# A change to a kernel

A Trainium2 kernel in raw Bass. Each change is traced through the code before it is run; then its result is given, and at the end why.

## The inputs

From the reference program:

~~~python
D_MODEL = 1024
BATCH = 1
SEQ = 128
DEPTH = 1
DEC_BATCH = 1
DEC_SEQ = 256
PAST_LEN = 128
GRID_W = 64
EPS = 1e-6
N_MOD = 6
A_HEADS = 8
A_HEAD_DIM = 64
A_V_DIM = 2 * A_HEAD_DIM
A_QK_W = A_HEADS * 2 * A_HEAD_DIM
A_V_W = A_HEADS * A_V_DIM
Q_BLOCK = 128
ROPE_BASE = 10000.0
S_INNER = 2 * D_MODEL
S_HEADDIM = 64
S_HEADS = S_INNER // S_HEADDIM
S_GROUPS = 4
S_HPG = S_HEADS // S_GROUPS
S_STATE = 128
S_CONV = 3
S_CHUNK = 128
S_CONV_CH = S_INNER + 2 * S_GROUPS * S_STATE
N_EXPERTS = 16
EC_FACTOR = 2
D_FF = 2 * D_MODEL
IN_SIZES = (A_QK_W, A_QK_W, A_V_W, S_INNER, S_CONV_CH, 2 * S_HEADS, 2 * D_MODEL)
IN_SPLIT = tuple(sum(IN_SIZES[:i + 1]) for i in range(len(IN_SIZES) - 1))
IN_WIDTH = sum(IN_SIZES)
kernel_name = 'hybrid_diffattn_ssd_ec_diffusion_step'
~~~

The reference program's inputs, by name, type and shape:

~~~text
x_prompt: float32 [1, 128, 1024]
x_sample: float32 [1, 256, 1024]
cache_k: float32 [1, 1, 128, 8, 128]
cache_v: float32 [1, 1, 128, 8, 128]
state_ssd: float32 [1, 1, 2, 32, 64, 128]
c: float32 [1, 1024]
c_ctx: float32 [1024]
w_ada: float32 [1, 1024, 6144]
b_ada: float32 [1, 6144]
g_pre_mix: float32 [1, 1024]
g_post_mix: float32 [1, 1024]
g_pre_ffn: float32 [1, 1024]
g_post_ffn: float32 [1, 1024]
w_in: float32 [1, 1024, 10304]
lam_q1: float32 [1, 64]
lam_k1: float32 [1, 64]
lam_q2: float32 [1, 64]
lam_k2: float32 [1, 64]
w_subln: float32 [1, 128]
conv_w: float32 [1, 3, 3072]
conv_b: float32 [1, 3072]
dt_bias: float32 [1, 2, 32]
a_log: float32 [1, 2, 32]
d_skip: float32 [1, 32]
w_ssd_norm: float32 [1, 2048]
w_o_attn: float32 [1, 1024, 1024]
w_o_ssd: float32 [1, 2048, 1024]
w_out: float32 [1, 1024, 1024]
w_router: float32 [1, 1024, 16]
w_gate: float32 [1, 16, 1024, 2048]
w_up: float32 [1, 16, 1024, 2048]
w_down: float32 [1, 16, 2048, 1024]
~~~

## The kernel

This version passes the check below. Parts that the changes do not touch are left out, as marked.

~~~python
import math
from contextlib import ExitStack
import numpy as np
import concourse.bass as bass
from concourse import mybir
F32 = mybir.dt.float32
U32 = mybir.dt.uint32
ALU = mybir.AluOpType
ACT = mybir.ActivationFunctionType
AX = mybir.AxisListType
P = 128
NT = 3
NTOK = NT * P
D = 1024
KT = D // P
EPS = 1e-6
CW = 512
A_HEADS, A_HD, A_VD = 8, 64, 128
S_INNER, S_HEADS, S_HD, S_GROUPS, S_STATE = 2048, 32, 64, 4, 128
# ... lines 20 to 30 left out
FF_SLOTS = 6
C_ID, C_ON, C_TF, C_TB, C_COS, C_SIN, C_IO, C_END = 0, 128, 256, 384, 512, 768, 1024, 1026
HEAD_ORDER = np.arange(P).reshape(2, 2, 2, A_HD // 4).transpose(0, 2, 1, 3).reshape(P)
ADA_ORDER = (0, 2, 1, 3, 4, 5, 6, 7, 8, 9, 10, 11)
V_A, V_B, V_DT, V_AL, V_DS, V_END = 0, 96, 209, 273, 337, 369
def mixer_chunks():
    todo = [(("ada", n), "w_ada", ADA_ORDER[n] * CW, 0, slot) for n, slot in enumerate("abde")]
    ring = [(("x", 4), "w_in", B0, 0), (("x", 5), "w_in", C0, 0)]
# ... lines 39 to 46 stand in the diff
        return ("ada", n), "w_ada", ADA_ORDER[n] * CW, 0, slot
    todo += [w_in("v", 0, 2), w_in("v", 1, 3), w_in("q", 0, 0), w_in("k", 0, 1), w_in("ga", 0, 2), ada(4), ada(5)]
    todo += [w_in("q", 1, 0), ada(6), w_in("k", 1, 1), ada(7), w_in("ga", 1, 2), ada(8), ada(9)]
    todo += [(("o_attn", 0), "w_o_attn", 0, 0, 0), ada(10)]
    todo += [(("out", 0), "w_out", 0, 0, 2), (("o_attn", 1), "w_o_attn", CW, 0, 3), (("out", 1), "w_out", CW, 0, 1)]
    todo += [ada(11, "c")]
    return todo
MIXER_CHUNKS = mixer_chunks()
# ... lines 55 to 73 left out
def lay_out_weights(inputs):
# ... lines 75 to 82 left out
    for e in range(NE):
        for c in range(EC):
# ... lines 85 to 93 left out
            elif c < 8:
                block = (gate, up)[u % 2][e][:, u // 2 * D + q * CW:u // 2 * D + (q + 1) * CW]
            elif not e:
# ... lines 97 to 108 left out
    half, nf = A_HD // 2, A_HD // 4
# ... lines 110 to 121 left out
class Count:
    def __init__(self, eng, sem):
        self.eng, self.sem, self.n = eng, sem, 0
    def do(self, ins):
        self.n += 1
        return ins.then_inc(self.sem, 1)
    def settle(self):
        self.eng.wait_ge(self.sem, self.n)
def build(nc, t_in, t_out, consts, scratch):
    ctx = ExitStack()
    with ctx:
        arena = ctx.enter_context(nc.sbuf_tensor("arena", [P, 53184], F32))
        psum = ctx.enter_context(nc.psum_tensor("psum", [P, 8, 512], F32))
        sems = {}
        def sem(name):
            if name not in sems:
                sems[name] = ctx.enter_context(nc.semaphore(name))
            return sems[name]
        def at(kib, *shape):
            n = int(np.prod(shape))
            off = int(kib * 256)
            assert off + n <= 53184, (kib, shape)
            v = arena[:, off:off + n]
            if len(shape) == 1:
                return v
            names = "abcd"[:len(shape)]
            return v.rearrange(f"p ({' '.join(names)}) -> p {' '.join(names)}",
                               **{k: s for k, s in zip(names[1:], shape[1:])})
        slots = [at(16 * s, KT, CW) for s in range(FF_SLOTS)]
# ... lines 151 to 171 left out
        free_after_ssd = sm[0]
# ... lines 173 to 179 left out
        mergedT = at(122, KT, NTOK)
        x_cm = at(32, KT, NTOK)
        rdiag = at(44, NT, P)
        cond_t = at(45.5, 32)
        x_sq = at(46, KT, NTOK)
        x_sum = at(60, NTOK)
        raw2 = at(32, 2, PAD + 2)
# ... lines 187 to 203 stand in the diff
        csT = at(152.25, 2, NT, P)
# ... lines 205 to 210 stand in the diff
        oTa = at(178, A_HEADS, NTOK)
        gaT = at(190, KT, NTOK)
        rope_raw = at(64, 2, 2 * P)
        rope_tmp = at(66, 2 * P)
        rope_partner = at(67, 2, 2 * P)
        prob = at(71, 2, 2, NTOK)
        amix = at(77, 2, NTOK)
# ... lines 218 to 220 left out
        proj_tmp = at(86, 2, NTOK)
# ... lines 222 to 224 left out
        wr, wr_scaled = at(free_after_ssd, KT, NE), at(free_after_ssd + 0.5, 2, KT, NE)
        wr_shift, wr_bias = at(free_after_ssd + 1.5, 2, KT, NE), at(free_after_ssd + 2.5, 2, NE)
        l_bias = at(free_after_ssd + 2.625, 2, NE)
        lg, affin = at(free_after_ssd + 2.75, NT, NE), at(free_after_ssd + 3, NT, NE)
        l_max, l_sum = at(free_after_ssd + 3.25, 4), at(free_after_ssd + 3.375, 4)
        affT = at(free_after_ssd + 3.5, NTOK)
# ... lines 231 to 257 left out
        weight_slot = {0: slots[0], 1: slots[1], 2: slots[2], 3: slots[3], "a": slots[4], "b": at(134, KT, CW),
# ... lines 259 to 262 left out
        chunk_no = {c[0]: n for n, c in enumerate(MIXER_CHUNKS)}
        chunk_slot = [c[4] for c in MIXER_CHUNKS]
        slot_load = [chunk_slot[:n].count(s_) for n, s_ in enumerate(chunk_slot)]
        last_in_slot = [max([m for m in range(n) if chunk_slot[m] == s_], default=None) for n, s_ in enumerate(chunk_slot)]
        AT = {}
        units = [(g, t) for g in range(S_GROUPS) for t in range(NT)]
# ... lines 269 to 274 left out
        NA = len(pairs)
# ... lines 276 to 311 left out
        def _(pe):
            n_p, n_x, n_f, n_t = [0], [0], [0], [0]
            x_ring = [4, 4, 0]
            AT["chunk_end"] = {}
            def p_written():
                pe.wait_ge(sem("p_free"), n_p[0])
            def x_written():
                pe.wait_ge(sem("x_free"), n_x[0])
            def p_bank(k=1):
                n = n_p[0]
                n_p[0] += k
                if n + k > 4:
                    pe.wait_ge(sem("p_free"), n + k - 4)
                return psum[:, n % 4] if k == 1 else None
            def p_done(mm):
                mm.then_inc(sem("p_ready"), 1)
# ... lines 328 to 332 left out
                    pe.wait_ge(sem("x_free"), n - size + 1)
# ... lines 334 to 337 left out
            def x_done(mm):
                mm.then_inc(sem("x_ready"), 1)
            def chunk(*key):
                n = chunk_no[key]
                slot = chunk_slot[n]
                pe.wait_ge(sem(f"w_in_slot{slot}"), 16 * (slot_load[n] + 1))
                return weight_slot[slot]
            def chunk_used(key, signal="p_ready", value=None):
                AT["chunk_end"][chunk_no[key]] = (signal, n_p[0] if value is None else value)
# ... lines 347 to 412 left out
            def first_tile(ct, half):
                w = weight_slot[0]
                if not half:
                    pe.wait_ge(sem("p_free"), first_n + ct - 3)
# ... lines 417 to 424 left out
            pe.wait_ge(sem("w_in_slot0"), 16)
# ... lines 426 to 453 left out
            pe.wait_ge(sem("p_free"), dt_at)
# ... lines 455 to 501 left out
            def back_to_cm(u):
                pe.wait_ge(sem("yn_ready"), u + 1)
                transposes([y1[:, u % 2, c * P:(c + 1) * P] for c in range(4)])
                cm_at.append(n_x[0])
            cm_at = []
            for u, (g, t) in enumerate(units):
# ... lines 508 to 513 left out
                if u + 1 < len(units):
                    inner_products(u + 1)
                side(second)
                if t == 0:
                    for d in range(2):
                        pe.wait_ge(sem("xdec_ready"), 4 * g + d + 1)
                        pe.wait_ge(sem("x_free"), btm_at)
                        b = x_bank()
                        mm = pe.matmul(b[:, :], BTM[:, 0, g * P:(g + 1) * P], xdec[:, d, :], start=True, stop=True)
                        x_done(mm)
                        AT.setdefault("st", []).append(n_x[0])
                if t == 1:
                    for d in range(2):
                        pe.wait_ge(sem("xdec_ready"), 4 * g + 2 + d + 1)
                        b = x_bank()
                        mm = pe.matmul(b[:, :], BTM[:, 1 + d, g * P:(g + 1) * P], xdec[:, d, :],
                                       start=True, stop=True)
                        x_done(mm)
                    hT1_at = n_x[0]
                for item in others:
                    side(item)
                if u:
                    back_to_cm(u - 1)
                pe.wait_ge(sem("m_ready"), u + 1)
                b = x_bank()
                AT.setdefault("y", []).append(n_x[0])
                for h in range(S_HPG):
                    o = b[:, h * S_HD:(h + 1) * S_HD]
                    xh = xTM[:, t, h * S_HD:(h + 1) * S_HD]
                    mm = pe.matmul(o, mbuf[:, u % 2, h, :], xh, start=True, stop=True)
                x_done(mm)
                if t:
                    if t == 1:
                        pe.wait_ge(sem("x_free"), hT1_at)
                        for d in range(2):
                            pe.wait_ge(sem(f"h0_in_d{d}_{g % 2}"), 16 * (g // 2 + 1))
                    for d in range(2):
                        fresh = (t == 1) == (d == 0)
                        b = x_bank()
                        mm = pe.matmul(b[:, :], BC[:, 4 + g, TOK[t]:TOK[t] + P],
# ... lines 554 to 581 stand in the diff
                    pe.wait_ge(sem("f_free"), n_f[0])
                n_f[0] += 1
                b = psum[:, 4]
                if kind == "ada":
                    ada(n, b).then_inc(sem("f_ready"), 1)
                    chunk_used((kind, n), "f_ready", n_f[0])
                    ada_at.append(("f_free", n_f[0]))
                else:
                    key = (kind, n // 4)
                    w = chunk(*key)
# ... lines 592 to 595 left out
                    if n % 4 == 3:
                        chunk_used(key, "f_ready", n_f[0])
                if kind in ("q", "k"):
                    ropes.append(n_f[0])
                    AT["qk_last"] = n_f[0]
            ropes = []
            x_ring_is(5, 3)
# ... lines 603 to 608 stand in the diff
                    fill(("q", "k")[t], 0)
            AT["v"] = n_p[0]
            assert n_p[0] % 2 == 0
            AT["attn"] = n_p[0]
            pe.wait_ge(sem("p_free"), AT["v"])
            pe.wait_ge(sem("rope_done"), 2)
            aT_at, o_at = [], []
            def key_blocks(t):
                return [(0, 0)] if t == 0 else [(b_, b_ + 1) for b_ in range(3)]
            def scores(i):
                h, t = pairs[i]
                k0, kn = (0, P) if t == 0 else (P, NTOK)
                n = n_p[0]
                AT.setdefault("scores", []).append(n)
                if t == 1:
                    pe.wait_ge(sem("rope_done"), 2 * h + 2)
                p_bank(2)
                for m in range(2):
                    r = slice(m * A_HD, (m + 1) * A_HD)
                    mm = pe.matmul(psum[:, (n + m) % 4, 0:kn], qT[r, h, t * P:(t + 1) * P],
                                   kT[r, h, k0:k0 + kn], start=True, stop=True)
                    p_done(mm)
            def out_of_attn(ct, ks):
                w = chunk("o_attn", ct // 4)
                for k in ks:
                    mm = pe.matmul(psum[:, o_bank[ct], 0:NTOK], w[:, k, ct % 4 * P:(ct % 4 + 1) * P], oTa[:, k, :],
# ... lines 635 to 640 left out
            for i in range(NA + 2):
# ... lines 642 to 645 left out
                if 1 <= i <= NA:
# ... lines 647 to 649 left out
                    aT_at.append(n_x[0])
                if i in middle:
                    fill(*middle[i])
                if i == NA:
                    AT["attn_end"] = n_p[0]
                if i >= NA:
                    ct = i - NA
                    n = n_p[0]
                    p_bank()
                    o_bank[ct] = n % 4
                    pe.wait_ge(sem("x_free"), o_at[NA - 4])
                    out_of_attn(ct, range(KT - 1))
                if 1 <= i <= NA:
                    h, t = pairs[i - 1]
                    pe.wait_ge(sem("x_free"), aT_at[i - 1])
# ... lines 665 to 701 left out
            pe.wait_ge(sem("merged_ready"), 2 * KT)
# ... lines 703 to 711 left out
                        pe.wait_ge(sem("x_free"), x2_at[t, k // 4])
# ... lines 713 to 787 left out
            pe.wait_ge(sem("p_free"), n_p[0] - 1)
            first_half_at = n_x[0]
            pe.wait_ge(sem("x_free"), first_half_at)
# ... lines 791 to 825 left out
            def combine(g, half):
# ... lines 827 to 832 left out
                for n, t in enumerate(TILES):
                    bank = combine_banks(g)[half][n]
# ... lines 835 to 840 left out
            def first_expert():
# ... lines 842 to 848 left out
                for c in range(EC):
# ... lines 850 to 865 left out
                    if c < 8:
                        j, up = c // 2, c % 2
                        bank, src, k0 = 2 * up + j % 2, x_in, 0
                        if not up:
                            pe.wait_ge(sem("h_done"), j + 1)
                    else:
                        j, up = (c - 8) // 2, c % 2
                        bank, src, k0 = 5 + j, hT, KT * up
# ... lines 874 to 970 left out
            def into_last_hidden(up):
                e = NE - 1
                w = unit(6 * e + 3 + up)
                for k in range(KT):
# ... lines 975 to 978 left out
                    for q in range(2):
                        mm = pe.matmul(psum[HALF * q:HALF * (q + 1), hidden_banks(e, 1)[up], :], xe[:, k, :],
# ... lines 981 to 1019 left out
        def _(sp):
            sp.dma_start(x_cm.rearrange("p k n -> p (k n)"), t_in["x_cm"]).then_inc(sem("x_in"), 16)
            sp.dma_start(vecs, t_in["vectors"]).then_inc(sem("vec_in"), 16)
            def used(*key):
                name, value = AT["chunk_end"][chunk_no[key]]
                sp.wait_ge(sem(name), value)
            def load_first(half, name):
                sp.dma_start(slots[0][:, 4 * half:4 * half + 4].rearrange("p k n -> p (k n)"),
                             mixer_w[chunk_no["x", 4], :, 4 * half * CW:4 * (half + 1) * CW]).then_inc(sem(name), 16)
            for n in range(NM - 1):
                slot, m = chunk_slot[n], last_in_slot[n]
                if n == chunk_no["ada", 2]:
                    load_first(0, "w_in_slot0")
# ... lines 1033 to 1040 stand in the diff
                sp.dma_start(weight_slot[slot].rearrange("p k n -> p (k n)"), mixer_w[n]).then_inc(sem(f"w_in_slot{slot}"), 16)
                if n == chunk_no["x", 5]:
                    sp.dma_start(lam_in.rearrange("p a d -> p (a d)"), t_in["lam"]).then_inc(sem("lam_in"), 16)
                    sp.dma_start(dt_w.rearrange("p k n -> p (k n)"), dt_cols).then_inc(sem("dtw_in"), 16)
                    sp.dma_start(cst[:, C_TF:C_END], consts[:, C_TF:C_END]).then_inc(sem("const_rest"), 16)
            def load(n, s):
                sp.dma_start(slots[s].rearrange("p k n -> p (k n)"), expert_w[n // EC, n % EC // 2, :, n % 2])\
                  .then_inc(sem(f"ff_slot{s}"), 16)
            def load_early(c, dst, k0, n=None):
                n_ = dst.shape[1]
                n = c if n is None else n
                sp.dma_start(dst.rearrange("p k n -> p (k n)"), expert_w[n // EC, n % EC // 2, :, n % 2, k0 * CW:(k0 + n_) * CW])\
                  .then_inc(sem(f"ff_early{c}"), 16)
            def chunk_used_up(c):
                if c >= 8 and c % 2:
                    sp.wait_ge(sem(f"d_ready{(c - 8) // 2}"), 1)
                elif c % 2:
                    sp.wait_ge(sem("gu_ready"), c // 2 + 1)
                else:
                    sp.wait_ge(sem("ff_used"), c // 2 + 1)
            def unit_used_up(m):
                e, u = divmod(m, 6)
                if e == NE - 1 and u == 2:
                    sp.wait_ge(sem("down_half"), e)
                elif u < 4:
                    sp.wait_ge(sem("up_ready" if u % 2 else "gate_ready"), 2 * e - 1 + u // 2)
                else:
                    sp.wait_ge(sem("down_ready" if u == 5 else "down_half"), e)
            used("o_attn", 0)
            load(1, 0)
            sp.wait_ge(sem("x_ready"), AT["aT_last"])
# ... lines 1072 to 1074 left out
            sp.wait_ge(sem("attn_over"), 1)
            load(6, 5)
            sp.dma_start(early_7.rearrange("p k n -> p (k n)"), mixer_w[NM - 1]).then_inc(sem("w_in_slotc"), 16)
# ... lines 1078 to 1083 left out
            sp.wait_ge(sem("xnew_ready"), 6)
# ... lines 1085 to 1089 left out
            sp.wait_ge(sem("x_free"), AT["routed"])
# ... lines 1091 to 1106 left out
            for m in range(FIRST_PAIR, 6 * NE):
                p, _ = pair_place(m)
                unit_used_up(m - 3)
                if m < 6 * NE - 3:
                    sp.dma_start(slot_pairs[p], expert_w[m // 6, m % 6]).then_inc(sem(f"ff_pair{p}"), 16)
# ... lines 1112 to 1122 left out
            for n, t in enumerate(TILES[:2]):
                sp.wait_ge(sem("out_ready"), n + 1)
                sp.dma_start(t_out["xs"][0, (t - 1) * P:t * P, :], x[:, t, :]).then_inc(sem("x_stored"), 16)
            for h in range(2):
                sp.wait_ge(sem("out_ready"), NT + h)
                sp.dma_start(t_out["xp"][0][:, h * CW:(h + 1) * CW], x[:, 0, h * CW:(h + 1) * CW]).then_inc(sem("x_stored"), 16)
            sp.wait_ge(sem("x_stored"), 16 * (NT + 1))
        n_store = [0]
        @block.gpsimd
        def _(pool):
            pool.memset(stat[:, 40:43], -0.5).then_inc(sem("pool_const"), 1)
            pool.wait_ge(sem("pool_const"), 1)
            def power(out, src, waits):
                pool.wait_ge(sem(waits[0]), waits[1])
                pool.tensor_tensor(out, src, stat[:, 40:41], ALU.pow).then_inc(sem("pow_done"), 1)
            def store(dst, src, waits):
                pool.wait_ge(sem(waits[0]), waits[1])
                n_store[0] += 1
                pool.dma_start(dst, src).then_inc(sem("stored"), 16)
            pool.wait_ge(sem("ms_ready"), 1)
            pool.tensor_tensor(stat[:, 0:3], stat[:, 4:7], stat[:, 40:43], ALU.pow).then_inc(sem("rstd_ready"), 1)
            pool.wait_ge(sem("x_free"), AT["csT"])
            pool.dma_start(scratch.rearrange("d t h l -> h d t l"), csT[0:32]).then_inc(sem("csT_out"), 16)
            pool.wait_ge(sem("csT_out"), 16)
            def load_cs(n):
                g, t = units[n // 2]
# ... lines 1149 to 1153 left out
            def load_h0(g):
                for d in range(2):
                    pool.dma_start(h0T[:, g % 2, d, :], t_in["h0_cm"][d, g]).then_inc(sem(f"h0_in_d{d}_{g % 2}"), 16)
# ... lines 1157 to 1161 left out
            def product(u):
                pool.wait_ge(sem("w_ready"), u + 1)
                pool.wait_ge(sem("e_ready"), u + 1)
                if u >= 2:
                    pool.wait_ge(sem("x_ready"), AT["y"][u - 2])
                pool.tensor_tensor(mbuf[:, u % 2], ebuf[:, 2 * (u % 2)], ebuf[:, 2 * (u % 2) + 1], ALU.mult)\
                    .then_inc(sem("m_ready"), 1)
                if u + 2 < len(units):
# ... lines 1170 to 1172 left out
            for u, (g, t) in enumerate(units):
                if u:
                    y_power(u - 1)
                if t == 0:
                    if g + 1 < S_GROUPS:
                        load_h0(g + 1)
                    for d in range(2):
                        store(t_out["state"][d, g], st_out[:, d], ("x_free", AT["st"][2 * g + d]))
# ... lines 1181 to 1186 stand in the diff
            store(t_out["v"][0, 0].rearrange("s h d -> s (h d)"), vT[:, 0, :], ("p_free", AT["v"]))
            for i in range(NA - 5):
                power(stat[:, 12 + i % 4:13 + i % 4], stat[:, 16 + i % 4:17 + i % 4], ("oms_ready", i + 1))
            for p0 in range(0, P, 16):
                d0 = int(HEAD_ORDER[p0])
                store(t_out["k"][d0:d0 + 16], kT[p0:p0 + 16, :, 0:P], ("f_free", AT["qk_last"]))
            for i in range(NA - 5, NA):
                power(stat[:, 12 + i % 4:13 + i % 4], stat[:, 16 + i % 4:17 + i % 4], ("oms_ready", i + 1))
            pool.wait_ge(sem("p_ready"), AT["scores"][-1])
# ... lines 1196 to 1201 left out
            pool.wait_ge(sem("x_ready"), AT["routed"])
# ... lines 1203 to 1211 left out
        def _(act):
            n_p, n_t, n_c = [0], [0], [0]
            use_of_conv = []
            def p_take():
                n = n_p[0]
                n_p[0] += 1
                act.wait_ge(sem("p_ready"), n + 1)
                return psum[:, n % 4]
            def p_free(ins):
                return ins.then_inc(sem("p_free"), 1)
# ... lines 1222 to 1227 left out
            act.activation(cond_t[:, 0:16], vec_a[:, 80:96], ACT.Tanh, scale=0.5).then_inc(sem("cond_t"), 1)
# ... lines 1229 to 1231 left out
            def ada(j):
                b = p_take()
                if j >= 2:
                    act.wait_ge(sem("x_ready"), AT["ada_x"][j - 2])
                p_free(act.activation(mod_rows[:, j % 2, :], b[:, :], ACT.Copy))
# ... lines 1237 to 1243 left out
            def conv_in(i, ch):
# ... lines 1245 to 1250 left out
                act.wait_ge(sem("p_free"), n_p[0])
# ... lines 1252 to 1262 left out
            def z_tanh(g, t, n):
                act.wait_ge(sem("p_free"), n)
                t_write()
                act.activation(th, zs2[:, g % 2, t, :], ACT.Tanh).then_inc(sem("t_ready"), 1)
# ... lines 1267 to 1288 left out
            for q in range(2):
                rows = slice(64 * q, 64 * q + 64)
                b = p_take()
                p_free(act.activation(dtT[rows], b[rows, 0:NTOK], ACT.Copy))
# ... lines 1293 to 1304 left out
            def distances(u):
                g, t = units[u]
                for d in range(2):
                    n = 2 * u + d
                    act.wait_ge(sem(f"cs_in{n % 4}"), 16 * (n // 4 + 1))
                    for h in range(S_HPG):
                        e_ = ebuf[:, n % 4, h, :]
                        last = act.activation(e_, e_, ACT.Identity, scale=-1.0,
                                              bias=cs[:, t, 32 * d + 8 * g + h:32 * d + 8 * g + h + 1])
                    last.then_inc(sem("d_ready"), 1)
            def decays(u):
                g, t = units[u]
                act.wait_ge(sem("far_ready"), u + 1)
                e_ = ebuf[:, 2 * (u % 2)].rearrange("p h l -> p (h l)")
                act.activation(e_, e_, ACT.Exp, scale=-1.0).then_inc(sem("e_ready"), 1)
                act.wait_ge(sem("x_free"), AT["cb"][u])
                for h in range(S_HPG):
                    last = act.activation(ebuf[:, 2 * (u % 2) + 1, h, :], cbm[:, u % 2, 0, :], ACT.Copy,
                                          scale=dt[:, t, 8 * g + h:8 * g + h + 1])
# ... lines 1324 to 1326 left out
            decays(0)
            items([("z", 0, 2)])
            distances(1)
            for u, (g, t) in enumerate(units):
                if u + 1 < len(units):
                    decays(u + 1)
                items(beside(g, t))
                if u + 2 < len(units):
# ... lines 1335 to 1347 stand in the diff
                act.wait_ge(sem("f_ready"), n_f[0])
                b = psum[:, 4]
                if kind in ("q", "k"):
                    i = n_rope[0]
                    n_rope[0] += 1
                    if i >= 2:
                        act.wait_ge(sem("rope_done"), i - 1)
                    act.activation((qT if kind == "q" else kT)[:, n, 0:P], b[:, 0:P], ACT.Copy)
                    act.activation(rope_raw[:, i % 2, :], b[:, P:NTOK], ACT.Copy).then_inc(sem("f_free"), 1)
                    act.wait_ge(sem("f_free"), n_f[0])
                    for p0 in range(0, P, 32):
                        p1 = p0 ^ 32
                        last = act.activation(rope_partner[p0:p0 + 32, i % 2, :], rope_raw[p1:p1 + 32, i % 2, :], ACT.Copy)
                    last.then_inc(sem("partner_ready"), 1)
                    return
                elif kind == "ga":
                    last = act.activation(gaT[:, n, :], b[:, 0:NTOK], ACT.Tanh, scale=0.5)
                else:
                    act.wait_ge(sem("x_ready"), AT["ada_x"][n - 2])
                    last = act.activation(mod_rows[:, n % 2, :], b[:, :], ACT.Copy)
                last.then_inc(sem("f_free"), 1)
            act.wait_ge(sem("merged_ready"), KT)
            for j in range(2):
                for t in range(NT):
                    b = p_take()
                    vb = 0 if t == 0 else t + 1
                    p_free(act.activation(vT[:, vb, j * CW:(j + 1) * CW], b[:, :], ACT.Copy))
                    if j and t < 2:
                        filled(("q", "k")[t], 0)
            def exps(i):
# ... lines 1378 to 1381 left out
                for m in range(2):
                    b = p_take()
                    p_free(act.activation(prob[:, i % 2, m, 0:kn], b[:, 0:kn], ACT.Exp, scale=A_HD ** -0.5,
# ... lines 1385 to 1393 left out
            for i in range(KT):
                b = p_take()
                if i >= 2:
                    act.wait_ge(sem("merged_ready"), KT + i - 1)
                p_free(act.activation(proj_tmp[:, i % 2, :], b[:, 0:NTOK], ACT.Copy, scale=0.5))
            def y_square(t, j):
                if t != TILES[0]:
                    act.wait_ge(sem("p_free"), n_p[0] - 1)
                b = p_take()
# ... lines 1403 to 1413 left out
            act.wait_ge(sem("x_free"), AT["oTa"])
# ... lines 1415 to 1440 left out
            def diagonals(n):
# ... lines 1442 to 1444 left out
                for q in range(4):
                    act.activation(diag[:, n % 2, q, :], ident, ACT.Copy,
                                   scale=gpost[:, KT + 4 * j + q, cnd:cnd + 1]).then_inc(sem("diag2_ready"), 1)
# ... lines 1448 to 1454 left out
            for j in range(4):
                act.wait_ge(sem("gu_ready"), j + 1)
                act.wait_ge(sem("h_done"), j + 1)
                act.activation(sg[:, j % 2, :], psum[:, j % 2, 0:2 * P], ACT.Silu).then_inc(sem("sg_ready"), 1)
# ... lines 1459 to 1462 left out
            for e in range(1, NE):
# ... lines 1464 to 1466 left out
                for u in range(2):
# ... lines 1468 to 1470 left out
                    act.activation(sg_wide, psum[:, hidden_banks(e, u)[0], :], ACT.Silu).then_inc(sem("sg_wide_ready"), 1)
# ... lines 1472 to 1487 left out
        def _(dve):
            c = Count(dve, sem("dve_step"))
            n_x, n_t, n_c = [0], [0], [0]
            x_ring = [4, 4, 0]
            z_at = {}
            def x_take():
                n = n_x[0]
                n_x[0] += 1
                dve.wait_ge(sem("x_ready"), n + 1)
# ... lines 1497 to 1499 left out
                return ins.then_inc(sem("x_free"), 1)
            def link(ins):
                c.do(ins)
                c.settle()
            def x_settle():
                dve.wait_ge(sem("x_free"), n_x[0])
# ... lines 1506 to 1566 left out
            dve.wait_ge(sem("x_ready"), n_x[0])
# ... lines 1568 to 1636 left out
            dve.wait_ge(sem("x_ready"), n_x[0])
            dve.tensor_tensor(tmp_a, t_tot, cs, ALU.subtract).then_inc(sem("cs_ready"), 1)
# ... lines 1639 to 1689 left out
            for u, (g, t) in enumerate(units):
                hd = slice(S_HPG * g, S_HPG * (g + 1))
                if t == 0:
                    for tt in range(NT):
                        b = x_take()
                        x_free(dve.tensor_copy(xTM[:, tt, :], b[:, :]))
# ... lines 1696 to 1698 left out
                if t == 1:
                    masked(u + 1)
                    for d in range(2):
# ... lines 1702 to 1704 left out
                        link(dve.tensor_tensor(hT1[:, d].rearrange("p (h e) -> p h e", e=S_HD),
                                               h0T[:, g % 2, d].rearrange("p (h e) -> p h e", e=S_HD),
                                               wide(e_tot[:, tt, 32 * d + 8 * g:32 * d + 8 * g + 8], S_HD), ALU.mult))
                        x_free(dve.tensor_tensor(hT1[:, d], hT1[:, d], b[:, :], ALU.add))
                if u + 1 < len(units):
# ... lines 1710 to 1712 left out
                if t != 1 and u + 1 < len(units):
# ... lines 1714 to 1716 left out
                if u + 1 < len(units):
                    weights(u + 1)
                if t == 0:
                    for d in range(2):
# ... lines 1721 to 1723 left out
                        x_free(dve.tensor_copy(st_out[:, d, :], b[:, :]))
# ... lines 1725 to 1729 left out
                yv = y1[:, u % 2, :]
                yh = yv.rearrange("p (h e) -> p h e", e=S_HD)
                link(dve.tensor_tensor(yh, xTM[:, t].rearrange("p (h e) -> p h e", e=S_HD), wide(d_skip[:, hd], S_HD), ALU.mult))
# ... lines 1733 to 1735 left out
                if t:
                    for d in range(2):
                        b = x_take()
                        x_free(dve.tensor_tensor(ytmp.rearrange("p (h e) -> p h e", e=S_HD),
# ... lines 1740 to 1742 left out
                        link(dve.tensor_tensor(yv, yv, ytmp, ALU.add))
                dve.wait_ge(sem("t_used"), z_at[g, t])
                dve.tensor_tensor(yv, yv, zs2[:, g % 2, t, :], ALU.mult).then_inc(sem("y_ready"), 1)
            mean_square(len(units) - 1)
            rstd_of(len(units) - 1)
            o_out(len(units) - 1)
            dve.wait_ge(sem("stored"), 32 * S_GROUPS)
# ... lines 1750 to 1759 stand in the diff
                i = n_rope[0]
                n_rope[0] += 1
                dst = qT[:, h, P:NTOK] if kind == "q" else kT[:, h, 2 * P:4 * P]
                dve.wait_ge(sem("partner_ready"), i + 1)
                c.do(dve.tensor_tensor(dst, rope_raw[:, i % 2, :], cos_t, ALU.mult))
                c.do(dve.tensor_tensor(rope_tmp, rope_partner[:, i % 2, :], sin_t, ALU.mult))
                c.settle()
                dve.tensor_tensor(dst, dst, rope_tmp, ALU.add).then_inc(sem("rope_done"), 1)
# ... lines 1768 to 1770 left out
            def row_maxima(i):
                n = AT["scores"][i]
                dve.wait_ge(sem("p_ready"), n + 2)
                b0 = n % 4
                link(dve.tensor_reduce(row_max[:, i % 2, :], psum[:, b0:b0 + 2, 0:keys(i)], AX.X, ALU.max))
                dve.tensor_scalar(neg_max[:, i % 2, :], row_max[:, i % 2, :], -(A_HD ** -0.5), None, ALU.mult)\
                   .then_inc(sem("nmax_ready"), 1)
            def mix(j):
                n = keys(j)
                dve.wait_ge(sem("p_free"), AT["scores"][j] + 2)
                link(dve.reciprocal(inv_sum[:, j % 2, :], row_sum[:, j % 2, :]))
                c.do(dve.tensor_tensor(inv_sum[:, j % 2, 1:2], inv_sum[:, j % 2, 1:2], lam_t[:, 4:5], ALU.mult))
                link(dve.tensor_scalar(amix[:, j % 2, 0:n], prob[:, j % 2, 0, 0:n], inv_sum[:, j % 2, 0:1], None, ALU.mult))
# ... lines 1784 to 1788 left out
            for i in range(NA + 2):
# ... lines 1790 to 1797 left out
                if 1 <= i <= NA:
# ... lines 1799 to 1804 left out
                    dve.tensor_tensor_reduce(out=o_junk, in0=o_sb[:, j % 4, :], in1=o_sb[:, j % 4, :],
                                             scale=1.0 / A_VD, scalar=EPS, op0=ALU.mult, op1=ALU.add,
# ... lines 1807 to 1835 left out
            def merge(i):
                dve.wait_ge(sem("p_free"), AT["attn_end"] + i + 1)
                tv = proj_tmp[:, i % 2, :]
                link(dve.scalar_tensor_tensor(tv, gaT[:, i, :], 1.0, tv, ALU.add, ALU.mult))
                dve.tensor_tensor(mergedT[:, i, :], mergedT[:, i, :], tv, ALU.add).then_inc(sem("merged_ready"), 1)
# ... lines 1841 to 1853 left out
            dve.wait_ge(sem("merged_ready"), 2 * KT)
# ... lines 1855 to 1857 left out
            def gated(t, j):
                n = 2 * TILES.index(t) + j
                at_ = AT["w_out"][n]
                dve.wait_ge(sem("p_free"), at_)
# ... lines 1862 to 1864 left out
            def y_mean(t):
                m = TILES.index(t)
                dve.wait_ge(sem("p_free"), AT["w_out"][2 * m + 1])
# ... lines 1868 to 1883 left out
            def logits(t):
# ... lines 1885 to 1889 left out
                dve.tensor_scalar(lg[:, t, :], lg[:, t, :], l_max[:, t:t + 1], None, ALU.subtract).then_inc(sem("lgm_ready"), 1)
# ... lines 1891 to 2007 left out
            def combined(g, half):
                for n, t in enumerate(TILES):
                    dve.wait_ge(sem("comb_ready"), 6 * g + 3 * half + n + 1)
                    acc = y[:, t, half * CW:(half + 1) * CW]
                    bank = psum[:, combine_banks(g)[half][n], :]
                    if g == 0:
                        dve.tensor_copy(acc, bank).then_inc(sem("comb_done"), 1)
                    else:
                        dve.tensor_tensor(acc, acc, bank, ALU.add).then_inc(sem("comb_done"), 1)
            def first_hidden_to_cm(j):
                dve.wait_ge(sem("hT_psum"), j + 1)
                dve.tensor_copy(hT[:, 4 * j:4 * j + 4, :].rearrange("p (q a) s -> p a q s", a=2),
                                psum[:, 4, 0:2 * P].rearrange("p (a q s) -> p a q s", a=2, q=2)).then_inc(sem("hT_done"), 1)
# ... lines 2021 to 2118 left out
~~~

## The check

Each version is built for the chip and then run in the instruction-level simulator with its race detector on. The run must end, and the outputs must be finite and agree with the reference within bounds. A version can fail by a data race, a semaphore race, a deadlock, NaN or inf, wrong values, a read of memory that it has not written, or a refusal by the build. The simulator fills memory that was never written with NaN and refuses most reads of bytes that still belong to an earlier tile.

## Change 1, to the kernel above

~~~diff
--- before.py
+++ after.py
@@ -39,8 +39,10 @@
     for g in range(S_GROUPS):
         ring += [(("x", g), "w_in", X0 + g * CW, 0), (("z", g), "w_in", Z0 + g * CW, 0)]
     ring += [(("g", j), "w_in", GS0 + j * CW, 0) for j in range(2)]
-    ring += [(("o_ssd", 2 * j + k), "w_o_ssd", j * CW, k) for j in range(2) for k in range(2)]
+    ring += [(("o_ssd", k), "w_o_ssd", 0, k) for k in range(2)]
     todo += [(*c, n % 2) for n, c in enumerate(ring)]
+    todo.insert(len(todo) - 1, (("o_ssd", 2), "w_o_ssd", CW, 0, 2))
+    todo.append((("o_ssd", 3), "w_o_ssd", CW, 1, "b"))
     def w_in(kind, j, slot):
         return (kind, j), "w_in", {"q": Q0, "k": K0, "v": V0, "ga": GA0}[kind] + j * CW, 0, slot
     def ada(n, slot=3):
@@ -187,17 +189,17 @@
         conv2 = at(35.25, 2, PAD)
         th = at(38.5, 512)
         xs = at(40.5, 4, PAD)
-        xTM = at(46.75, NT, 512)
+        xTM = at(48, NT, 512)
         dtT = at(46.75, NTOK)
-        zs2 = at(52.75, 2, NT, 512)
-        h0T = at(64.75, 2, 2, 512)
-        hT1 = at(72.75, 2, 512)
-        xdec = at(76.75, 2, 512)
-        y1 = at(80.75, 2, 512)
-        ytmp = at(84.75, 512)
-        junk = at(86.75, 512)
-        cbm = at(88.75, 2, 2, P)
-        st_out = at(90.75, 2, 512)
+        zs2 = at(54.0, 2, NT, 512)
+        h0T = at(66.0, 2, 2, 512)
+        hT1 = at(74.0, 2, 512)
+        xdec = at(78.0, 2, 512)
+        y1 = at(82.0, 2, 512)
+        ytmp = at(86.0, 512)
+        junk = at(88.0, 512)
+        cbm = at(90.0, 2, 2, P)
+        st_out = at(92.0, 2, 512)
         BC = at(134, 8, PAD)
         BTM = at(146.25, NT, 512)
         oT = at(152.25, 16, NTOK)
@@ -205,6 +207,13 @@
         mbuf = at(122, 2, S_HPG, P)
         ebuf = at(176.25, 4, S_HPG, P)
         gsT = at(192.25, KT, NTOK)
+        HT = NTOK // 2
+        t1 = at(54, KT, HT)
+        t2 = at(82, KT, HT)
+        v1, v5 = at(204.5, 4, HT), at(88, 4, HT)
+        proj4, c22 = at(free_after_ssd, 4, HT), at(91, 2, HT)
+        b11, b12 = oT[:, 0:KT, 0:HT], oT[:, 0:KT, HT:NTOK]
+        b21, b22 = oT[:, KT:16, 0:HT], oT[:, KT:16, HT:NTOK]
         qT = at(134, A_HEADS, NTOK)
         kT = at(146, A_HEADS, 512)
         vT = at(162, 4, D)
@@ -554,28 +563,56 @@
                                        h0T[:, g % 2, d, :] if fresh else hT1[:, d, :], start=True, stop=True)
                         x_done(mm)
             AT["gs"] = n_p[0]
+            AT["y_over"] = n_x[0]
+            gs = AT["gs"]
+            f0 = gs % 4
+            def part(bank, ct, w, b):
+                for k in range(KT):
+                    mm = pe.matmul(psum[:, bank, 0:HT], w[:, k, ct * P:(ct + 1) * P], b[:, k, :],
+                                   start=k == 0, stop=k == KT - 1)
+                return mm
             pe.wait_ge(sem("x_free"), cm_at[5])
-            for j in range(2):
-                n0 = n_p[0]
-                p_bank(4)
-                for k2 in range(2):
-                    if j == 0 and k2 == 1:
-                        back_to_cm(len(units) - 1)
-                        x_written()
-                    key = ("o_ssd", 2 * j + k2)
-                    w = chunk(*key)
-                    for ct in range(4):
-                        for k in range(KT):
-                            mm = pe.matmul(psum[:, (n0 + ct) % 4, 0:NTOK], w[:, k, ct * P:(ct + 1) * P],
-                                           oT[:, k2 * KT + k, :], start=k2 == 0 and k == 0,
-                                           stop=k2 == 1 and k == KT - 1)
-                        if k2 == 1:
-                            p_done(mm)
-                    if k2 == 1:
-                        chunk_used(key)
-                    else:
-                        mm.then_inc(sem("half_used"), 1)
-                        chunk_used(key, "half_used", j + 1)
+            p_bank(4)
+            w = chunk("o_ssd", 0)
+            for ct in range(4):
+                p_done(part((f0 + ct) % 4, ct, w, b11))
+                if ct == 2:
+                    back_to_cm(len(units) - 1)
+            w = chunk("o_ssd", 1)
+            pe.wait_ge(sem("x_free"), cm_at[10])
+            for ct in range(4):
+                pe.wait_ge(sem("p_free"), gs + ct + 1)
+                p_done(part((f0 + ct) % 4, ct, w, b21))
+            x_written()
+            pe.wait_ge(sem("pool_sum"), 3)
+            for ct in range(4):
+                pe.wait_ge(sem("p_free"), gs + 4 + ct + 1)
+                p_done(part((f0 + ct) % 4, ct, weight_slot[2], t1))
+            n_p[0] = gs + 12
+            AT["s1_used"] = n_p[0]
+            chunk_used(("o_ssd", 2))
+            pe.wait_ge(sem("vector_sum"), 3)
+            for ct in range(4):
+                pe.wait_ge(sem("p_free"), gs + 8 + ct + 1)
+                mm = part((f0 + ct) % 4, ct, weight_slot[0], b12)
+            mm.then_inc(sem("product_done"), 1)
+            chunk_used(("o_ssd", 0), "product_done", 1)
+            pe.wait_ge(sem("vector_sum"), 5)
+            for ct in range(4):
+                part(4 + ct, ct, slots[4], t2).then_inc(sem("product_done"), 1)
+            w = chunk("o_ssd", 3)
+            pe.wait_ge(sem("vector_sum"), 6)
+            for ct in range(4):
+                pe.wait_ge(sem("product_read"), ct + 1)
+                mm = part((f0 + ct) % 4, ct, w, b21)
+                mm.then_inc(sem("product_done"), 1)
+            chunk_used(("o_ssd", 3), "product_done", 9)
+            pe.wait_ge(sem("vector_sum"), 7)
+            for ct in range(4):
+                mm = part(4 + ct, ct, weight_slot[1], b22)
+                mm.then_inc(sem("product_done"), 1)
+            chunk_used(("o_ssd", 1), "product_done", 13)
+            pe.wait_ge(sem("product_read"), 8)
             fills = []
             def fill(kind, n):
                 if n_f[0]:
@@ -603,6 +640,7 @@
             AT["v0"] = n_p[0]
             for t in range(NT):
                 tm_tile(("v", 0), t)
+            pe.wait_ge(sem("product_read"), 12)
             for t in range(NT):
                 tm_tile(("v", 1), t)
                 if t < 2:
@@ -1033,8 +1071,13 @@
                 if n == chunk_no["x", 4]:
                     load_first(1, "w_in_rest")
                     continue
-                if slot in (2, 3) and m is None:
-                    sp.wait_ge(sem("ssd_over"), 1)
+                if n == chunk_no["o_ssd", 2]:
+                    sp.wait_ge(sem("y_ready"), 10)
+                elif n == chunk_no["o_ssd", 3]:
+                    sp.wait_ge(sem("x_ready"), AT["y_over"])
+                elif n == chunk_no["v", 1]:
+                    sp.wait_ge(sem("p_ready"), AT["s1_used"])
+                    sp.wait_ge(sem("vector_sum"), 4)
                 if m is not None:
                     name, value = AT["chunk_end"][m]
                     sp.wait_ge(sem(name), value)
@@ -1181,6 +1224,15 @@
                 if u + 1 < len(units):
                     product(u + 1)
             y_power(len(units) - 1)
+            pool.wait_ge(sem("y_ready"), len(units))
+            pool.tensor_tensor(t1, b12, b11, ALU.subtract).then_inc(sem("pool_sum"), 1)
+            n_b = slot_load[chunk_no["o_ssd", 3]] + 1
+            pool.wait_ge(sem("w_in_slotb"), 16 * n_b)
+            for half in range(2):
+                ks = slice(4 * half, 4 * half + 4)
+                pool.wait_ge(sem("vector_sum"), half + 1)
+                pool.tensor_tensor(weight_slot[2][:, ks], weight_slot[2][:, ks], weight_slot["b"][:, ks], ALU.add)\
+                    .then_inc(sem("pool_sum"), 1)
             pool.wait_ge(sem("p_ready"), AT["v0"] + 1)
             pool.dma_start(kT[:, :, P:2 * P], t_in["ck_cm"]).then_inc(sem("ck_in"), 16)
             pool.dma_start(vT[:, 1, :], t_in["cache_v"][0, 0].rearrange("s h d -> s (h d)")).then_inc(sem("cv_in"), 16)
@@ -1335,13 +1387,12 @@
                     distances(u + 2)
                 act.wait_ge(sem("y_ready"), u + 1)
                 act.activation(junk, y1[:, u % 2, :], ACT.Square, accum_out=stat[:, 36 + u % 2:37 + u % 2]).then_inc(sem("ysq_ready"), 1)
-            for i in range(KT):
-                b = p_take()
-                if i >= 2:
-                    act.wait_ge(sem("merged_ready"), i - 1)
-                else:
+            for dst in (v1, proj4, v5):
+                if dst is v5:
                     act.wait_ge(sem("ssd_over"), 1)
-                p_free(act.activation(proj_tmp[:, i % 2, :], b[:, 0:NTOK], ACT.Copy, scale=0.5))
+                for ct in range(4):
+                    b = p_take()
+                    p_free(act.activation(dst[:, ct], b[:, 0:HT], ACT.Copy, scale=0.5))
             n_f, n_rope = [0], [0]
             def filled(kind, n):
                 n_f[0] += 1
@@ -1750,10 +1801,52 @@
             dve.wait_ge(sem("p_free"), AT["gs"])
             x_settle()
             dve.memset(lam_t[:, 6:7], 0.0).then_inc(sem("ssd_over"), 1)
-            for i in range(KT):
-                dve.wait_ge(sem("p_free"), AT["gs"] + i + 1)
-                dve.scalar_tensor_tensor(mergedT[:, i, :], gsT[:, i, :], 1.0, proj_tmp[:, i % 2, :],
-                                         ALU.add, ALU.mult).then_inc(sem("merged_ready"), 1)
+            def merge(i, lo, src):
+                return dve.scalar_tensor_tensor(mergedT[:, i, lo:lo + HT], gsT[:, i, lo:lo + HT], 1.0, src, ALU.add, ALU.mult)
+            gs = AT["gs"]
+            dve.wait_ge(sem("w_in_slot2"), 16)
+            dve.wait_ge(sem("p_ready"), gs + 4)
+            for half in range(2):
+                ks = slice(4 * half, 4 * half + 4)
+                dve.tensor_tensor(weight_slot[0][:, ks], weight_slot[0][:, ks], weight_slot[2][:, ks], ALU.subtract)\
+                   .then_inc(sem("vector_sum"), 1)
+            dve.wait_ge(sem("pool_sum"), 1)
+            dve.tensor_tensor(b12, b22, b12, ALU.subtract).then_inc(sem("vector_sum"), 1)
+            dve.tensor_tensor(t2, b22, t1, ALU.subtract).then_inc(sem("vector_sum"), 1)
+            dve.wait_ge(sem("vector_sum"), 2)
+            dve.wait_ge(sem("w_in_slotb"), 16 * (slot_load[chunk_no["o_ssd", 3]] + 1))
+            dve.tensor_tensor(slots[4], weight_slot["b"], weight_slot[0], ALU.subtract).then_inc(sem("vector_sum"), 1)
+            for i in range(4):
+                dve.wait_ge(sem("p_free"), gs + 4 + i + 1)
+                link(dve.tensor_tensor(proj4[:, i], proj4[:, i], v1[:, i], ALU.add))
+                merge(i, 0, proj4[:, i])
+            dve.wait_ge(sem("p_ready"), gs + 8)
+            dve.wait_ge(sem("vector_sum"), 4)
+            dve.tensor_tensor(b21, b21, t2, ALU.subtract).then_inc(sem("vector_sum"), 1)
+            dve.wait_ge(sem("vector_sum"), 5)
+            dve.tensor_tensor(weight_slot[1], weight_slot[1], slots[4], ALU.subtract).then_inc(sem("vector_sum"), 1)
+            dve.wait_ge(sem("p_free"), gs + 12)
+            for i in range(4):
+                dve.wait_ge(sem("product_done"), 1 + i + 1)
+                link(dve.scalar_tensor_tensor(v1[:, i], psum[:, 4 + i, 0:HT], 0.5, v1[:, i], ALU.mult, ALU.add))
+                dve.scalar_tensor_tensor(proj4[:, i], psum[:, (gs + i) % 4, 0:HT], 0.5, v1[:, i], ALU.mult, ALU.add)\
+                   .then_inc(sem("product_read"), 1)
+                dve.wait_ge(sem("product_read"), i + 1)
+                link(dve.tensor_tensor(c22[:, i % 2], proj4[:, i], v5[:, i], ALU.add))
+                c.do(dve.tensor_tensor(v5[:, i], v5[:, i], v1[:, i], ALU.add))
+                merge(4 + i, HT, c22[:, i % 2])
+            for i in range(4):
+                dve.wait_ge(sem("product_done"), 5 + i + 1)
+                dve.scalar_tensor_tensor(proj4[:, i], psum[:, (gs + i) % 4, 0:HT], 0.5, proj4[:, i], ALU.mult, ALU.add)\
+                   .then_inc(sem("product_read"), 1)
+                dve.wait_ge(sem("product_read"), 4 + i + 1)
+                merge(4 + i, 0, proj4[:, i]).then_inc(sem("merged_ready"), 1)
+            c.settle()
+            for i in range(4):
+                dve.wait_ge(sem("product_done"), 9 + i + 1)
+                dve.scalar_tensor_tensor(v5[:, i], psum[:, 4 + i, 0:HT], 0.5, v5[:, i], ALU.mult, ALU.add).then_inc(sem("product_read"), 1)
+                dve.wait_ge(sem("product_read"), 8 + i + 1)
+                merge(i, HT, v5[:, i]).then_inc(sem("merged_ready"), 1)
             x_ring[:] = 5, 3, n_x[0]
             n_rope = [0]
             def rope(kind, h):
~~~

### Trace

1. Hunks in order.
   - `mixer_chunks`: SP order becomes o_ssd 0 (slot 0), o_ssd 2 (slot 2), o_ssd 1 (slot 1), o_ssd 3 (slot "b"), then v0 (slot 2), v1 (slot 3), q0 (slot 0).
   - Layout: `xTM` goes to 48 KiB and the `zs2`..`st_out` group shifts by 1.25 KiB. New views are `t1`, `t2`, `v1`, `v5`, `proj4`, `c22` and four quarters of `oT`.
   - PE: seven half-width products replace the projection, using p banks, banks 4..7, `product_done` and `product_read`.
   - PE: a wait for `product_read` 12 is added before v1's tiles.
   - SP: new waits for o_ssd 2, o_ssd 3 and v1, replacing `ssd_over`.
   - Pool: `t1` and two half sums into slot 2, counted in `pool_sum`.
   - ACT: copies into `v1`, `proj4`, `v5`.
   - DVE: `vector_sum` 1..7 and the new merges.

2. Is the algebra right? With A11, A12, A21, A22 = chunks 0, 1, 2, 3:
   - slot 2 becomes A21+A22 and slot 0 becomes A11−A21.
   - `slots[4]` = A22−(A11−A21), and slot 1 becomes A12−`slots[4]`.
   - `t1` = B12−B11, `b12` becomes B22−B12, `t2` = B22−`t1`, and `b21` becomes B21−`t2`, which is the negated T4.
   - C11 = P1+P2. `v1` gains P6, `proj4` = `v1`+P7, and `c22` = `proj4`+`v5` goes to `merge(4 + i, HT, ...)`.
   - C21 adds the product with the negated T4. C12 = `v5`+`v1`+P3.

   This is Winograd's scheme with the 0.5 carried throughout. Values agree.

3. Counts. P1, P2 and P5 raise `p_ready` to gs+4, gs+8, gs+12, and ACT frees the same twelve. `n_p[0] = gs + 12` matches, and its parity is kept for `assert n_p[0] % 2 == 0`. `product_done`: P7's last matmul gives 1, P6 gives 2..5, P4 gives 6..9, P3 gives 10..13. DVE waits for 2+i, 6+i, 10+i. `merged_ready` gets 4+4 = KT, which ACT's `act.wait_ge(sem("merged_ready"), KT)` needs. These close.

4. PSUM. Can P6 enter banks 4..7 while x data is there? `x_written()` stands before P5 and closes it. P4 rewrites the P7 banks after `product_read` ct+1, which the P7 read raises; P3 follows P4's fourth such wait, and each P6 read was settled by `link` before that increment. The v tiles reuse p banks after `product_read` 8. Bank 4's fill comes after 12. No bank conflict found.

5. Same-engine reads on DVE. `v1` is linked before use, `proj4` is awaited through `product_read`, `v5` by `c.settle()`, slot 0 by `vector_sum` 2, `t2` by 4, `slots[4]` by 5. The Trainium skill's Vector engine page says its drain does not make a read after write safe, so each of these reads needs a wait or an explicit drain between it and the write; all have one.

6. SBUF aliases.
   - `t1` (54 to 60) lies on `zs2`; Pool waits `y_ready` 12, raised by the last `zs2` multiply.
   - `t2` (82 to 88) lies on `y1` and `ytmp`; DVE writes it after the last `o_out` and `x_settle()`.
   - `v5` (88 to 91) covers `junk` and part of `cbm`; ACT waits `ssd_over`.
   - `c22` (91 to 92.5) reaches into `st_out`; DVE has waited `stored` 128.
   - `v1` ends at 207.5 KiB: 212480 bytes against 53184·4 = 212736. It fits; what else sits above 204.5 is in left-out lines.
   - `proj4` is written without `ssd_over`, but P2 stands behind `back_to_cm(11)` and its `yn_ready` wait on PE. The names at `sm[0]` are left out.
   - Slot 2 (32 to 48) covers `th` and `xs`. Their last uses relative to `y_ready` 10 are left out.

7. Slot "b" (134 to 150) lies on `BC` and part of `BTM`. Its load waits `x_ready` at `y_over`, after the last y matmul. Its later owners `qT` and `kT` are written after `merged_ready` KT or after the first v tile; by then PE has passed `vector_sum` 7. Ordered.

8. Reuse of slots by the next loads, one at a time.
   - v0 into slot 2: waits `p_ready` gs+12. P5 waited `pool_sum` 3, and Pool waited `vector_sum` 1 and 2, so DVE's reads of slot 2 are covered.
   - v1 into slot 3 (48 to 64): DVE's read of `t1` is the `t2` operation, `vector_sum` 4, awaited; P5's read is covered by `s1_used`.
   - The next load into slot 1 waits `product_done` 13. P3 waited `vector_sum` 7. Covered.
   - q0 into slot 0: `chunk_used(("o_ssd", 0), "product_done", 1)`. Who reads slot 0? At the end P7 on PE, and also DVE in `dve.tensor_tensor(slots[4], weight_slot["b"], weight_slot[0], ALU.subtract)`, which raises `vector_sum` to 5.

9. Does anything order that DVE read before q0's DMA? SP's history before q0: `p_ready` gs+12, `vector_sum` 4, then `product_done` 1. P7 is preceded on PE by `pe.wait_ge(sem("vector_sum"), 3)` and `p_free` up to gs+12. Those frees come from ACT, behind `ssd_over` and P5; P5 stands behind `pool_sum` 3, which reaches back to `vector_sum` 2 only. PE's wait for 5 comes after the matmul that raises `product_done` to 1. So the strongest knowledge SP holds is `vector_sum` 4, one short. The load writes all 16 KiB of slot 0 that the fifth operation may still be reading.

10. Would timing hide it? Pool's two half sums, P5 and P7 all follow the arrival of slot "b", while the DVE subtraction starts soon after that arrival and `t2`. In a usual schedule the subtraction finishes first and the values stay right. Yet no semaphore states this, and the engines are independent, so a detector that asks for an ordering path would report the pair.

11. Deadlock? SP loads o_ssd 3 after the y matmuls, which need none of the new sums; DVE, Pool and PE waits run forward in step 3's order. Pool's cache loads wait for v0's first tile, which needs DVE's sums and reads, SP's load of v0 and ACT's `p_free`, none of which waits for the cache loads. No cycle. New operands are fp32 SBUF on Pool and at most one PSUM input on DVE, so they are legal.

12. Weighing: algebra, banks, counts and most aliases close. The one place without a closing line is q0's DMA into slot 0 against the read that raises `vector_sum` to 5. The forecast is a reported data race, with a pass possible if the detector judges only by actual overlap in time.

Verdict before the run: it fails with a data race (chance of passing: 27 in 100).

### Result

The version failed with a data race.

~~~text
RaceCondition: Single-core race (core 0)
WRITE(arena) without proper synchronization with prior op READ(arena) which is DVE instruction #485, but this WRITE is only synchronized with DVE instructions through #484. The current op is SDMA packets on HWDGE queue of SP (qSPDynamicHW) engines 0,1,2,3,4,5,6,7,8,9,10,11,12,13,14,15 (#28 on engine 0).
Prior Instruction I-7300 : DVE TensorTensor wait:S[w_in_slotb]>=32 out=[dt.float32@arena_set+16384:[[53184, 128], [1, 4096]]] in=[dt.float32@arena_set+34304:[[53184, 128], [1, 4096]], dt.float32@arena_set:[[53184, 128], [1, 4096]]] op=AluOpType.subtract  update:S[vector_sum]++1
Current Instruction I-4563 :  SP DMACopy wait:S[product_done]>=1 out=[dt.float32@arena_set:[[53184, 128], [1, 4096]]] in=[dt.float32@in_mixer_chunks_set+11534336:[[4096, 128], [1, 4096]]] queue=qSPDynamicHW mode=Copy oob_is_err=True cce_op=AluOpType.bypass single_packet=False ant_dge_precooked=True  update:S[w_in_slot0]+=16
~~~

## Trying a fix

Step 9 found this fault. Instruction I-7300 is the fifth sum, DVE #485, and DMA I-4563, waiting for `product_done` 1, knows only #484, `vector_sum` 4. A repair must carry 5 to SP; P6's first increment, `product_done` 2, already follows PE's wait for it.

~~~diff
--- before.py
+++ after.py
@@ -597,5 +597,5 @@
                 mm = part((f0 + ct) % 4, ct, weight_slot[0], b12)
             mm.then_inc(sem("product_done"), 1)
-            chunk_used(("o_ssd", 0), "product_done", 1)
+            chunk_used(("o_ssd", 0), "product_done", 2)
             pe.wait_ge(sem("vector_sum"), 5)
             for ct in range(4):
~~~

The first P6 matmul follows PE's wait for `vector_sum` 5 and comes after P7, so count 2 covers both last readers of slot 0. P6 needs nothing from q0's load, so no cycle arises, and no total changes. The slot 1, 2 and 3 reloads and the cache loads have ordering paths in the printed lines. The remaining risk is a later conflict over the left-out small buffers or the copied and merged values, which the first report could have hidden. Chance of passing: 85 in 100.

The patched version passed the check.

The run confirms that waiting for `product_done` 2 clears the report and that no other fault shows in the check; the patched version was not run on a chip. The patch cures the fault. It gives up some overlap: q0's load can no longer start before P6's first product is complete. A wait for `vector_sum` 5 on SP before that load would be another place to mend.

## Why change 1 failed

The deciding rule is that the waits or explicit drains before a reload must together imply the last access to the old bytes on each compute engine. Here the code's own chain of waits implied P7 on PE but not the fifth sum on DVE. Before the change PE alone read this chunk, so the increment on its last matmul, `half_used`, was enough.

The Trainium skill's architecture page says that engines run in parallel unless a semaphore orders them, and calls unsynchronised access to the same memory a real hazard. A chip could therefore form `slots[4]` from q0's weights, though timing might hide it; not run.

The trace in hindsight. Steps 8 and 9 decided it and hold: the first names both last readers of slot 0, the second follows SP's knowledge to its end. Step 10's view that the subtraction usually finishes first is a timing guess, not run. Step 6 left `th`, `xs` and the names at `sm[0]` to left-out lines; the patched version, which differs only in the awaited value, passed with them unchanged, which settles them for the check. Its run likewise bears out step 11's finding that there is no deadlock.

To carry over. When a change makes another engine read or write a buffer that is later reloaded, check that the waits before the reload together imply the last access on each engine, by following which increment every wait in the chain really implies.
